# Transformer block with seven-product FFNs, rotary attention, pooling and gating

A Trainium2 kernel in Tile, and a series of changes to it. Each change is traced through the code, then its result is given.

The kernel runs a first feed-forward part, a mixing part with attention, pooling and gates, and a second feed-forward part over 1024 rows of width 1024. Large matrix products are done as seven half-size products, and each operand is split into `hi` and `lo` parts so that `three` matmuls stand for one fp32 product. PSUM is shared by two tags, `mm` and `acc`, with four banks each; SBUF rows live in the pool `keep` under `tmp`, `raw`, `h` and `gain`, and `Stream` loads weights into `raw` slots, or a place given with the piece, ahead of use. `Rows` transposes a block of rows into a PSUM bank and splits it into the operand tiles `X`, while `Entry.run` interleaves that with the first products. Tile tracks every access, places the semaphores and hands a slot on once all accesses to its tile are done.

## The inputs

The reference program's inputs, by name, type and shape:

~~~text
x: float32 [1, 1024, 1024]
ffn1_norm: float32 [1, 1024]
ffn1_w1: float32 [1, 1024, 2816]
ffn1_w3: float32 [1, 1024, 2816]
ffn1_w2: float32 [1, 2816, 1024]
mix_norm: float32 [1, 1024]
w_in: float32 [1, 1024, 4864]
w_branch_attn: float32 [1, 256, 1024]
w_branch_pool: float32 [1, 512, 1024]
pool_w: float32 [1, 4, 128, 128]
pool_scale: float32 [1, 512]
w_out: float32 [1, 1024, 1024]
ffn2_norm: float32 [1, 1024]
ffn2_w1: float32 [1, 1024, 2816]
ffn2_w3: float32 [1, 1024, 2816]
ffn2_w2: float32 [1, 2816, 1024]
final_norm: float32 [1024]
~~~

## The kernel

This version passes the check below. Parts that the changes do not touch are left out, as marked.

~~~python
import math
from contextlib import ExitStack
import numpy as np
import concourse.bass as bass
import concourse.tile as tile
from concourse import mybir
from concourse._compat import with_exitstack
F32 = mybir.dt.float32
F32R = mybir.dt.float32r
AF = mybir.ActivationFunctionType
OP = mybir.AluOpType
AX = mybir.AxisListType
P = 128
S = 1024
D = 1024
NT = S // P
KT = D // P
DFF = 2816
NFT = DFF // P
EPS = 1e-6
HALF = 512
HD = 64
SC = HD ** -0.5
GROUPS = 3
HPAIRS = 2
POOL_WINDOWS = (2, 4, 8, 16)
NEG = -1.0e30
RAW_BUFS = 7
TMP_BUFS = 3
# ... lines 30 to 36 left out
class Stream:
    def __init__(self, nc, pool):
        self.nc, self.pool = nc, pool
        self.pieces, self.tiles = [], {}
        self.depth = self.n_loaded = self.n_used = self.n_back = self.end = 0
    def load(self):
        while self.n_loaded < min(self.end, self.n_back + self.depth):
            j = self.n_loaded
            src, shape, *place = self.pieces[j]
            t = self.pool.tile([P, 1024], F32, tag="raw", bufs=RAW_BUFS, name=f"raw{j}") if not place else place[0](f"raw{j}")
            n = math.prod(shape)
            v = t[:, :n]
            if len(shape) == 2:
                v = v.rearrange("p (a c) -> p a c", a=shape[0])
            if len(shape) == 3:
                a = v.rearrange("p (a k c) -> p a k c", a=shape[0], k=shape[1])
                for k in range(shape[1]):
                    self.nc.sync.dma_start(a[:, :, k], src[:, :, k])
            else:
                self.nc.sync.dma_start(v, src)
            self.tiles[j] = v
            self.n_loaded += 1
    def get(self):
        j = self.n_used
        self.n_used += 1
        return self.tiles.pop(j)
    def back(self, n=1):
        self.n_back += n
        self.load()
NPAIR = NFT // 2
PAIRS = [slice(j, min(j + 2, NPAIR)) for j in range(0, NPAIR, 2)]
class Product:
    def __init__(self, left, right, loads, drops, to):
        self.left, self.right, self.loads, self.drops, self.to = left, right, loads, drops, to
DOWN = [
# ... lines 72 to 79 left out
MIX = []
# ... lines 81 to 85 left out
AHEAD = 4
def three(hi_lo_l, hi_lo_r):
    lh, ll = hi_lo_l
    rh, rl = hi_lo_r
    return ((lh, rh), (lh, rl), (ll, rh))
# ... lines 91 to 119 left out
):
    nc = tc.nc
    ve, ac, gp, pe = nc.vector, nc.scalar, nc.gpsimd, nc.tensor
    def sbuf(name, side="left", bufs=1):
        return tc.tile_pool(name=name, bufs=bufs, side=side, reuse_waits="tile")
# ... lines 125 to 127 left out
    psum = ctx.enter_context(tc.tile_pool(name="psum", bufs=4, space=bass.MemoryType.PSUM))
    dram = ctx.enter_context(tc.tile_pool(name="dram", bufs=1, space=bass.MemoryType.DRAM))
    def bank(tag, name):
        return psum.tile([P, HALF], F32, tag=tag, name=name)
    def tmp(name):
        return keep.tile([P, 1024], F32, tag="tmp", bufs=TMP_BUFS, name=name)
    def row(name):
        return keep.tile([P, 1024], F32, tag="raw", bufs=RAW_BUFS, name=name)
    def h_tile(name):
        return keep.tile([P, D], F32, tag="h", bufs=NT, name=name)
    consts.tile([P, 24], F32, name="pad")
    ident = consts.tile([P, P], F32, name="ident")
    ones = consts.tile([P, P], F32, name="ones")
    mhalf = consts.tile([P, 1], F32, name="mhalf")
    consts.tile([P, 32], F32, name="pad2")
# ... lines 143 to 145 left out
    h_dram = [[dram.tile([P, D], F32, name=f"h{i}_dram{t}") for t in range(NT)] for i in range(2)]
    def load_gain(src, name):
        t = keep.tile([P, D], F32, tag="gain", bufs=1, name=f"gain_{name}")
        nc.scalar.dma_start(t, src.to_broadcast([P, D]))
        return t
# ... lines 151 to 162 left out
        def qkv(hp, j):
            by = w_qkv[hp * GROUPS + n].rearrange("j p (k c) -> p j k c", k=2)
            return by[:, :, :, j * P:(j + 1) * P], (4, 2, P)
# ... lines 166 to 173 left out
    def w_o_block(kn, s):
        k, n = kn
        return w_o_by[k][:, 2 * s:2 * s + 2, n * HALF:(n + 1) * HALF], (2, HALF)
    LATE = [([(pool_w, (512,))], None, 512)] + [([(w_ab[d], (768,))], None, 768) for d in range(KT)]
# ... lines 178 to 183 left out
    late_w = [dram.tile([P, 2, late[2]], F32, name=f"late_w{i}") for i, late in enumerate(LATE)]
# ... lines 185 to 194 left out
    def squares(t, out):
        inv[t] = small.tile([P, 2], F32, tag="nst", name=f"nst_{t}")
        ac.activation(out, h[t], AF.Square, accum_out=inv[t][:, 0:1])
    def inverse(t):
        st = inv[t]
        ve.tensor_scalar(st[:, 0:1], st[:, 0:1], 1.0 / D, EPS, op0=OP.mult, op1=OP.add)
        gp.tensor_tensor(st[:, 1:2], st[:, 0:1], mhalf, op=OP.pow)
    def scaled(t, out, gain):
        ve.scalar_tensor_tensor(out, h[t], inv.pop(t)[:, 1:2], gain, op0=OP.mult, op1=OP.mult)
    def scaled_part(t, c, gain):
        ve.scalar_tensor_tensor(h[t][:, c], h[t][:, c], inv[t][:, 1:2], gain[:, c], op0=OP.mult, op1=OP.mult)
# ... lines 206 to 211 left out
    SUMS = ("t4", "b22", "b11", "t2", "b21", "t3", "t1")
    LOWS, HIGHS = slice(0, HALF), slice(HALF, S)
    def sums_of_x(pool, name, order, **kw):
        return {
            s: tuple(pool.tile([P, 4, HALF], F32R, name=f"x{part}_{s}_{name}", **kw) for part in ("hi", "lo"))
            for s in order
        }
    class Sevens:
        def __init__(self, name, X, fw, fs=None):
            self.name, self.X, self.fw, self.fs = name, X, fw, fs or fw
            self.n_lo = 0
        def half_tile(self, tag, n):
            return self.fs.tile([P, HALF], F32, tag=tag, bufs=4, name=f"{tag}_{self.name}{n}")
        def split(self, src, n, eng=None):
            w = self.fw.tile([P, 2, HALF], F32R, tag="wc", bufs=4, name=f"wc_{self.name}{n}")
            ac.activation(w[:, 0], src, AF.Copy)
            self.n_lo += 1
            eng = eng or (ve if self.n_lo % 3 == 0 else gp)
            eng.tensor_tensor(w[:, 1], src, w[:, 0].bitcast(F32), op=OP.subtract)
            return w
        def product(self, p, w, x, start=True):
            hi, lo = self.X[x]
            for k in range(4):
                r = slice(k * P, (k + 1) * P)
                for q, (a, b) in enumerate(three((w[:, 0, r], w[:, 1, r]), (hi[:, k, :], lo[:, k, :]))):
                    pe.matmul(p, a, b, start=(start and k == 0 and q == 0), stop=(k == 3 and q == 2),
                              skip_group_check=not start)
    ORDER = (1, 6, 2, 7, 5, 4, 3)
    class Quad:
        def __init__(self, sv, n):
            self.sv, self.n = sv, n
            self.a = []
            self.bank, self.w = {}, {}
        def get(self):
            r = raws.get()
            self.a += [r[:, :HALF], r[:, HALF:]]
        def operand(self, m, eng=None):
            if not self.a or (m not in (1, 2) and len(self.a) == 2):
                self.get()
            a11, a12 = self.a[:2]
            a21, a22 = self.a[2:] or (None, None)
            n, half_tile = self.n, self.sv.half_tile
            if m == 1:
                src = a11
            elif m == 2:
                src = a12
            elif m == 4:
                src = a22
            elif m == 6:
                self.s1 = half_tile("s", f"{n}1")
                ve.tensor_tensor(self.s1, a21, a22, op=OP.add)
                self.s2 = half_tile("s", f"{n}2")
                ve.tensor_tensor(self.s2, self.s1, a11, op=OP.subtract)
                src = self.s2
            elif m == 7:
                src = half_tile("s", f"{n}3")
                ve.tensor_tensor(src, a11, a21, op=OP.subtract)
            elif m == 5:
                src = self.s1
            else:
                src = half_tile("s", f"{n}4")
                ve.tensor_tensor(src, a12, self.s2, op=OP.subtract)
            self.w[m] = self.sv.split(src, f"{n}{m}", eng)
        def run(self, m, back=True):
            if m not in self.w:
                self.operand(m)
            w, n = self.w.pop(m), self.n
            x = {1: "b11", 2: "b21", 3: "b22", 4: "t4", 5: "t1", 6: "t2", 7: "t3"}[m]
            key = {1: "x", 2: "x", 5: "v", 3: "v"}.get(m, m)
            if m not in (2, 3):
                self.bank[key] = bank("mm" if key in ("x", "v") else "acc", f"u_{self.sv.name}{n}{m}")
            self.sv.product(self.bank[key], w, x, start=m not in (2, 3))
            if m == 3 and back:
                raws.back(2)
            return self.bank[key]
    class Rows:
        def __init__(self, X, what, src, t, tag="acc"):
            q = t % 4
            self.hi, self.lo = (v[:, :, q * P:(q + 1) * P] for v in X[what])
            p = bank(tag, f"x_{what}_{t}")
            self.p = p.rearrange("p (k q) -> p k q", k=4)
            for k in range(4):
                pe.transpose(self.p[:, k, :], src[:, k * P:(k + 1) * P], ident)
            ac.activation(self.hi, self.p, AF.Copy)
        def lower(self):
            ve.tensor_tensor(self.lo, self.p, self.hi.bitcast(F32), op=OP.subtract)
    class Entry:
        def __init__(self, sv, todo, low, more):
            self.sv, self.todo, self.low, self.more = sv, todo, low, more
            self.banks = {}
        def operand(self, i):
            if i < len(self.todo):
                self.todo[i][0].operand(self.todo[i][1], gp)
        def out(self, i):
            self.todo[i][2](self.todo[i][1], self.banks.pop(i))
        def product(self, i):
            self.banks[i] = self.todo[i][0].run(self.todo[i][1])
        def run(self, high, after, first=0):
            X = self.sv.X
            y = high(4, 1)
            for t in range(4, NT):
                i = first + 2 * (t - 4)
                k = i + 1
                self.product(i)
                if t + 1 < NT:
                    high(t + 1, 0)
                lo = self.low[t - 4]
                b11, b21, b12, b22 = lo[:, LOWS], lo[:, HIGHS], y[:, LOWS], y[:, HIGHS]
                s = Rows(X, "b22", b22, t)
                t1, t3 = b11, b21
                t2, t4 = (self.sv.half_tile("s", f"{n}_{t}") for n in ("t2", "t4"))
                ve.tensor_tensor(t1, b12, b11, op=OP.subtract)
                ve.tensor_tensor(t2, b22, t1, op=OP.subtract)
                ve.tensor_tensor(t4, t2, b21, op=OP.subtract)
                gp.tensor_tensor(t3, b22, b12, op=OP.subtract)
                s.lower()
                self.operand(i + 2)
                self.out(i)
                self.product(k)
                self.operand(k + 2)
                rs = [Rows(X, what, src, t) for what, src in (("t1", t1), ("t2", t2), ("t4", t4), ("t3", t3))]
                if t + 1 < NT:
                    y = high(t + 1, 1)
                for r in rs:
                    r.lower()
                self.out(k)
                after(t)
                if t >= NT - 2:
                    self.more(t - NT + 2)
    class Pair:
        def __init__(self, sv, j, sums, early=False, spare=False):
            self.sv, self.j, self.sums = sv, j, sums
            self.place_of = [h_tile if spare else tmp, h_tile if early else tmp]
            self.u2 = (lambda n: h_tile(f"u2_{n}")[:, :HALF]) if spare else (lambda n: sv.half_tile("u", n))
            self.y = []
            self.A, self.B = Quad(sv, f"{j}a"), Quad(sv, f"{j}b")
            self.u = {}
        def place(self, row, cols):
            while len(self.y) <= row:
                self.y.append(self.place_of[len(self.y)](f"y_{self.sv.name}{self.j}_{len(self.y)}"))
            return self.y[row][:, cols]
        def a(self, m):
            self.a_out(m, self.A.run(m))
        def b(self, m):
            self.b_out(m, self.B.run(m))
        def a_out(self, m, p):
            lows, highs = slice(0, HALF), slice(HALF, S)
            u2 = self.place(0, highs)
            if m == 1:
                ac.activation(u2, p, AF.Copy)
            elif m == 6:
                ve.tensor_tensor(u2, p, u2, op=OP.add)
            elif m == 2:
                ac.activation(self.place(0, lows), p, AF.Silu)
            elif m == 7:
                ve.tensor_tensor(self.place(1, lows), p, u2, op=OP.add)
            elif m == 5:
                c22 = self.place(1, highs)
                ve.tensor_tensor(c22, p, self.place(1, lows), op=OP.add)
                ac.activation(c22, c22, AF.Silu)
            elif m == 4:
                u3 = self.place(1, lows)
                ve.scalar_tensor_tensor(u3, p, -1.0, u3, op0=OP.mult, op1=OP.add)
                ac.activation(u3, u3, AF.Silu)
            else:
                ve.tensor_tensor(u2, p, u2, op=OP.add)
                ac.activation(u2, u2, AF.Silu)
        def b_out(self, m, p):
            lows, highs = slice(0, HALF), slice(HALF, S)
            u, j = self.u, self.j
            if m == 1:
                u[2] = self.u2(f"{j}2")
                ac.activation(u[2], p, AF.Copy)
            elif m == 6:
                ve.tensor_tensor(u[2], p, u[2], op=OP.add)
# ... lines 387 to 389 left out
            elif m == 7:
                u[3] = self.sv.half_tile("u", f"{j}3")
                ve.tensor_tensor(u[3], p, u[2], op=OP.add)
            elif m == 5:
                c = self.sv.half_tile("u", f"{j}4")
                ve.tensor_tensor(c, p, u[3], op=OP.add)
                d = self.place(1, highs)
# ... lines 397 to 405 left out
        def finish(self, place=None):
            for _ in self.parts(place):
                pass
        def parts(self, place=None):
            j, y = self.j, self.y
            lows, highs = slice(0, HALF), slice(HALF, S)
            a11, a21, a12, a22 = (y[0][:, lows], y[0][:, highs], y[1][:, lows], y[1][:, highs])
            def spill(m, src):
                nc.sync.dma_start(self.sums[m][j // 2][:, j % 2, :], src)
# ... lines 415 to 427 left out
            spill(0, e)
    def up(sv, sums, between, name, room, begun):
        with tc.manual_schedule():
            last = ORDER[-1]
# ... lines 432 to 495 left out
    def spilled(name):
        return [
            [dram.tile([P, js.stop - js.start, HALF], F32, name=f"gs_{name}{m}_{js.start}") for js in PAIRS]
            for m in range(7)
        ]
    class Down:
        def __init__(self, name, sums, half_tile, pair):
            self.name, self.sums, self.half_tile = name, sums, half_tile
            self.parts = pair.parts(self.place)
            self.steps = [(m, s) for m in range(len(DOWN)) for s in range(len(PAIRS))]
            self.held, self.g, self.ops, self.banks = {}, {}, {}, {}
            self.n_lo = 0
            self.right = {}
        def size(self, i):
            js = PAIRS[self.steps[i][1]]
            return js.stop - js.start
        def place(self, name):
            return self.dp.tile([P, 1024], F32, tag="sum", bufs=1, name=name)
        def load(self, i, alloc=None):
            alloc = alloc or (tmp if i > 3 else lambda n: self.dp.tile([P, 1024], F32, tag="g", bufs=2, name=n))
            m, s = self.steps[i]
            g = alloc(f"g_{self.name}{i}").rearrange("p (a c) -> p a c", a=2)[:, :self.size(i)]
            nc.sync.dma_start(g, self.sums[DOWN[m].left][s])
            self.g[i] = g
        def split(self, side, srcs, n):
            hi, lo = (
                self.dp.tile([P, 2, HALF], F32R, tag=f"{side}{part}", bufs=3, name=f"{side}{part}_{self.name}{n}")
# ... lines 523 to 571 left out
        def add(self, m, t):
            for (th, n), sign in DOWN[m].to:
                hs = h[4 * th + t][:, n * HALF:(n + 1) * HALF]
                ve.scalar_tensor_tensor(hs, self.banks[m][t], 0.5 * sign, hs, op0=OP.mult, op1=OP.add)
        def run(self, pool, after, tick=None):
            def half_tile(tag, n):
                return pool.tile([P, HALF], F32, tag=tag, bufs=4, name=f"{tag}_{self.name}{n}")
# ... lines 579 to 609 left out
    gain1 = consts.tile([P, KT], F32, name="gain1")
    warm = consts.tile([P, 1], F32, name="warm")
    cnt = consts.tile([P, 4, 16], F32, name="cnt")
    psc = consts.tile([P, 4], F32, name="psc")
    nc.scalar.dma_start(gain1, ffn1_norm)
    ac.activation(warm, mhalf, AF.Silu)
    scope = ExitStack()
    X = sums_of_x(scope.enter_context(sbuf("x1")), "f1", SUMS)
    for t in range(NT):
        h.append(h_tile(f"x{t}"))
    def load_rows(*ts):
        for t in ts:
            nc.sync.dma_start(h[t], x[t * P:(t + 1) * P, :])
    gain_row = keep.tile([P, D], F32, tag="gain", bufs=1, name="gain_ffn1")
# ... lines 624 to 626 left out
    def load_all():
        nc.scalar.dma_start(ident, c_ident)
        load_rows(0, 1, 2, 3)
        raws.depth = 2
# ... lines 631 to 639 left out
        raws.load()
    def pre_run(sv, todo, first, low):
        return Entry(sv, [(*((q.A, m, q.a_out), (q.B, m, q.b_out))[k],) for q, m in todo for k in range(2)], low,
                     lambda n: first.A.operand((6, 7)[n]))
    def begin_up1():
        load_all()
        idle = bank("mm", "idle")
        def keep_on(n):
            for _ in range(n):
                pe.matmul(idle[:, :P], ones, ones, start=True, stop=True)
        def widen(b):
            k = slice(4 * b, 4 * b + 4)
            ve.tensor_copy(columns[:, k], gain1[:, k, None].to_broadcast([P, 4, P]))
        def gains(b):
            p = bank("acc", f"gain{b}")
            for k in range(4):
                pe.transpose(p[:, k * P:(k + 1) * P], columns[:, 4 * b + k], ident)
            return p
        r = {}
        def rows(t, what, c):
            scaled_part(t, c, gain_row)
            r[t] = Rows(X, what, h[t][:, c], t)
        keep_on(12)
        widen(0)
        squares(0, square)
        widen(1)
        inverse(0)
        g = [gains(b) for b in range(2)]
        keep_on(2)
        ve.tensor_copy(gain_row[:, LOWS], g[0])
        squares(1, square)
        squares(2, square)
        rows(0, "b11", LOWS)
        inverse(1)
        keep_on(2)
        inverse(2)
        squares(3, square)
        rows(1, "b11", LOWS)
        r[0].lower()
        keep_on(3)
        rows(2, "b11", LOWS)
        inverse(3)
        r[1].lower()
        keep_on(3)
        pairs = [Pair(sv1, j, sums, True, j == 2) for j in range(3)]
        entry = pre_run(sv1, [(q, m) for m in (1, 2) for q in pairs[:2]] + [(pairs[2], m) for m in (1, 2)],
                        pairs[0], h[:4])
        entry.operand(0)
        rows(3, "b11", LOWS)
        r[2].lower()
        keep_on(2)
        r[3].lower()
        ve.tensor_copy(gain_row[:, HIGHS], g[1])
        entry.product(0)
        entry.operand(1)
        square2 = columns_tile
        squares(4, square2)
        for t in (0, 1):
            rows(t, "b21", HIGHS)
        entry.product(1)
        entry.out(0)
        entry.operand(2)
        entry.operand(3)
        inverse(4)
        r[0].lower()
        for t in (2, 3):
            rows(t, "b21", HIGHS)
            r[t - 1].lower()
        entry.product(2)
        entry.out(1)
        squares(5, square2)
        r[3].lower()
        entry.product(3)
        entry.operand(4)
        entry.out(2)
        entry.operand(5)
        entry.out(3)
        def high(t, part):
            if part == 0:
                inverse(t)
                return
            scaled(t, h[t], gain_row)
            return h[t]
# ... lines 723 to 733 left out
    def down_room(name):
        return dstack.enter_context(sbuf(f"down_{name}"))
    def room1():
        scope.close()
        X_mix.update(sums_of_x(mstack.enter_context(sbuf("xa")), "mix", ("b21", "b11")))
        return down_room("f1")
    def load_residual():
        for t in range(NT):
            h[t] = h_tile(f"h{t}")
            nc.scalar.dma_start(h[t], x[t * P:(t + 1) * P, :])
        gains_of.append(load_gain(mix_norm, "mix"))
    def load_small():
        nc.scalar.dma_start(cnt, c_cnt.to_broadcast([P, 4, 16]))
        nc.scalar.dma_start(psc, pool_scale)
# ... lines 748 to 754 left out
    qk_dram = [dram.tile([2, 2, HD, S], F32, name=f"qk{u}") for u in range(HPAIRS * GROUPS)]
    rot_dram = [[dram.tile([2, 2, 2, 16, HALF], F32, name=f"rot{u}_{n}") for n in range(2)]
                for u in range(HPAIRS * GROUPS)]
    table_dram = [dram.tile([P, 2, HALF], F32, name=f"table{g}") for g in range(GROUPS)]
    v_dram = [dram.tile([P, 2, S], F32, name=f"v{u}") for u in range(HPAIRS * GROUPS)]
    pool_dram = [dram.tile([P, 2, S], F32, name=f"pool{g}") for g in range(4)]
    gate_dram = [dram.tile([P, 2, S], F32, name=f"gate{d}") for d in range(KT)]
# ... lines 762 to 773 left out
    class Mix:
        def __init__(self, sv, q):
            self.kind, self.g, self.hp = MIX[q]
            self.q = q
            self.quad = Quad(sv, f"m{q}")
            self.order = self.g if self.kind in ("qk", "v") else 0
            self.y, self.then = [], None
        def place(self, row_, half):
            while len(self.y) <= row_:
                n = f"y_m{self.q}_{len(self.y)}"
                early = self.q < 2 and not self.y
                self.y.append(fm.tile([P, S], F32, tag="y", bufs=2, name=n) if early else h_tile(n))
            return by_tiles(self.order, self.y[row_], half)
        def out(self, m, p):
            p = from_bank(self.order, p)
            gate = self.kind == "gate"
            if m == 1:
                ac.activation(self.place(0, 1), p, AF.Copy)
            elif m == 6:
                u2 = self.place(0, 1)
                ve.tensor_tensor(u2, p, u2, op=OP.add)
            elif m == 2:
                ac.activation(self.place(0, 0), p, AF.Sigmoid if gate else AF.Copy)
            elif m == 7:
                ve.tensor_tensor(self.place(1, 0), p, self.place(0, 1), op=OP.add)
            else:
                if m == 5:
                    c = self.place(1, 1)
                    ve.tensor_tensor(c, p, self.place(1, 0), op=OP.add)
                elif m == 4:
                    c = self.place(1, 0)
                    ve.scalar_tensor_tensor(c, p, -1.0, c, op0=OP.mult, op1=OP.add)
                else:
                    c = self.place(0, 1)
                    ve.tensor_tensor(c, p, c, op=OP.add)
                if gate:
                    self.then = c
        def activate(self):
            if self.then is not None:
                ac.activation(self.then, self.then, AF.Sigmoid)
                self.then = None
        def finish(self):
            return {"qk": self.rotate, "v": self.turn, "pool": self.window, "gate": self.store}[self.kind]()
# ... lines 817 to 845 left out
        def turn(self):
            yield 1
            for hp in range(HPAIRS):
                u = hp * GROUPS + self.g
                parts = [keep.tile([P, S], F32R, tag="h", bufs=NT, name=f"v{u}_{part}") for part in range(2)]
# ... lines 851 to 862 left out
        def window(self):
            yield 1
            for a in range(2):
# ... lines 866 to 877 left out
                st = small.tile([P, 16], F32, tag="pst", name=f"pst{g}")
# ... lines 879 to 903 left out
    def load_pool_w():
        pool_w_in.append(fm.tile([P, 2, HALF], F32R, tag="y", bufs=2, name="pool_w"))
        nc.sync.dma_start(pool_w_in[0].bitcast(F32), late_w[0])
    tables = {}
    def load_table(g):
        tables[g] = keep.tile([P, 2, HALF], F32, tag="gain", bufs=1, name=f"table{g}_in")
        nc.sync.dma_start(tables[g], table_dram[g])
    def split_late(i):
# ... lines 912 to 916 left out
        if op is None:
            hi = keep.tile([P, 1024], F32R, tag="tmp", bufs=TMP_BUFS, name=f"late_hi{i}")[:, :n]
# ... lines 919 to 944 left out
    def split_ring(u, n):
        hi, lo, y = ring[u][n // 2]
        c = (LOWS, HIGHS)[n % 2]
        ac.activation(hi[:, c], y[:, c], AF.Copy)
        gp.tensor_tensor(lo[:, c], y[:, c], hi[:, c].bitcast(F32), op=OP.subtract)
    def first_ring():
        load_ring(0, lambda dt, n: keep.tile([P, S], dt, tag="h", bufs=NT, name=n))
# ... lines 952 to 955 left out
    def part_tile(name):
        return keep.tile([P, S], F32R, tag="h", bufs=NT, name=name)
    def row_part(name):
        return keep.tile([P, S], F32R, tag="raw", bufs=RAW_BUFS, name=name)
    v_of = {}
    def load_values(u, tile=part_tile):
        v_of[u] = [tile(f"v{u}_{part}_in") for part in range(2)]
        for part, v in enumerate(v_of[u]):
            nc.sync.dma_start(v.bitcast(F32), v_dram[u][:, part])
# ... lines 965 to 975 left out
    def mix_operand(k):
        if k < len(items):
            q, m = items[k]
            if q == len(mixes):
                mixes.append(Mix(svm, q))
            mixes[q].quad.operand(m, None if k > 1 else gp)
    entry = Entry(svm, [(q.quad, m, q.out) for j in (0, 2) for m in (1, 2) for q in mixes[j:j + 2]], h[:4],
                  mix_operand)
    with sbuf("steps1", "right") as pool:
        rows_y = {}
        def own_row(n):
            return pool.tile([P, D], F32, tag="row", bufs=3, name=n)
        given, wide = [], {}
        def load_rope():
            given.append(own_row("rope")[:, :768].rearrange("p (i c) -> p i c", i=GROUPS * NT))
            nc.sync.dma_start(given[0], c_rope)
        def widen(g):
            wide[g] = own_row(f"wide{g}").rearrange("p (s j t a c) -> p s j t a c", s=2, j=4, t=2, a=4)
            for s in range(2):
                for t in range(2):
                    src = given[0][:, g * NT + 4 * t:g * NT + 4 * t + 4, None, 16 * s:16 * s + 16]
                    gp.tensor_copy(wide[g][:, s, :, t], src.to_broadcast([P, 4, 4, 16]))
        def make_table(g, tag):
            tab = own_row(f"table{g}").rearrange("p (s c) -> p s c", s=2)
            for s in range(2):
                p = bank(tag, f"table{g}_{s}")
                for j in range(4):
                    pe.transpose(p[:, j * P:(j + 1) * P], wide[g][:, s, j].rearrange("p t a c -> p (t a c)"),
                                 ident)
                ac.activation(tab[:, s, :], p, AF.Copy)
            nc.scalar.dma_start(table_dram[g], tab)
        def rows_first(t, tag):
            rs = [Rows(X_mix, "b11", h[t][:, LOWS], t, tag), Rows(X_mix, "b21", h[t][:, HIGHS], t, tag)]
            for r in rs:
                r.lower()
        def after1(m, t):
            if m == len(DOWN) - 3:
                nc.sync.dma_start(h_dram[0][t], h[t])
                squares(t, own_row(f"square{t}"))
            elif m == len(DOWN) - 1:
                nc.sync.dma_start(h_dram[0][4 + t], h[4 + t])
                if t < 3:
                    rows_y[4 + t] = tmp(f"hn_mix{4 + t}")
                    squares(4 + t, rows_y[4 + t])
                if 0 < t < 3:
                    inverse(3 + t)
        def scale_in_place(t):
            scaled(t, h[t], gains_of[0])
        tasks = {
            4: [(load_rope,), (load_small,)],
            9: [(widen, 0)],
            10: [(make_table, 0, "mm")],
            15: [(widen, 1)],
            16: [(make_table, 1, "acc")],
            21: [(widen, 2)],
            22: [(make_table, 2, "mm")],
            31: [(inverse, 0)],
            32: [(inverse, 1), (scale_in_place, 0)],
            33: [(inverse, 2), (scale_in_place, 1), (rows_first, 0, "mm")],
            34: [(inverse, 3), (scale_in_place, 2), (rows_first, 1, "mm")],
            35: [(scale_in_place, 3), (rows_first, 2, "mm")],
            37: [(rows_first, 3, "acc")],
            39: [(entry.operand, 0), (entry.operand, 1)],
        }
        def tick(i):
            for f, *args in tasks.get(i, ()):
                f(*args)
# ... lines 1043 to 1045 left out
    dstack.close()
    X_mix.update(sums_of_x(mstack.enter_context(sbuf("xb")), "mix", ("b22", "t2", "t3", "t1", "t4")))
    def high_mix(t, part):
        if part == 0:
# ... lines 1050 to 1054 left out
    def after_mix(t):
        if t == 4:
            rows_y[7] = tmp("hn_mix7")
            squares(7, rows_y[7])
    with tc.manual_schedule():
# ... lines 1060 to 1062 left out
        for k in range(len(items) + 4):
# ... lines 1064 to 1086 left out
            if k == 7 * 12:
                tables.clear()
                mask = keep.tile([P, 384], F32, tag="gain", bufs=1, name="mask")
# ... lines 1090 to 1099 left out
    y_pool = [left_b.enter_context(sbuf(f"pool{g}")).tile([P, 2, S], F32R, name=f"pool_in{g}") for g in range(4)]
# ... lines 1101 to 1106 left out
    def open_w_o():
        wo_pools.append(wo.enter_context(sbuf(f"wo{len(wo_pools)}", "right")))
    def w_o_tile(i):
        w_o_parts[i] = wo_pools[i // 2 % 2].tile([P, 2, 2, HALF], F32R, tag="wo", bufs=2, name=f"w_o{i}")
        return w_o_parts[i]
    def load_w_o(i):
        w = w_o_tile(i)
        nc.sync.dma_start(w.rearrange("p q a c -> p q (a c)").bitcast(F32), late_w[late_o[divmod(i, 2)]])
    def load_block(kn, st, alloc, name):
        t = alloc(name).rearrange("p (a c) -> p a c", a=2)
        nc.sync.dma_start(t, w_o_block(kn, st)[0])
        return t
# ... lines 1119 to 1133 left out
    def load_whole(i):
        w_o_in[i] = load_block(DOWN[i // 2].right[0], i % 2, row, f"w_o_in{i}")
    def split_whole(i, eng):
        w, src = w_o_tile(i), w_o_in.pop(i)
        ac.activation(w[:, 0], src, AF.Copy)
# ... lines 1139 to 1144 left out
    N = len(slots)
    uses = [hp * GROUPS + g for hp, g, i in slots if i == 0]
    def ring_tile(dt, name):
        return rings.tile([P, S], dt, tag="ring", bufs=8, name=name)
    stats = [att_small.tile([P, GROUPS, NT, 4], F32, name=f"stats{hp}") for hp in range(HPAIRS)]
    own_stats = {}
    st_dram = [[dram.tile([S, 4], F32, name=f"st{hp}_{g}") for g in range(GROUPS)] for hp in range(HPAIRS)]
# ... lines 1152 to 1158 left out
    def send_stats(hp, g):
        for d, v in by_token(g, st_dram[hp][g], own_stats[hp, g]):
            nc.sync.dma_start(d, v)
    def get_stats(hp, g):
        for d, v in by_token(0, st_dram[hp][g], stats[hp][:, g]):
            nc.sync.dma_start(v, d)
    f_of = {}
    def make_factors(hp, eng):
        st = stats[hp]
        m, l = st[:, :, :, 0:2], st[:, :, :, 2:4]
        top = att_small.tile([P, 1, NT, 2], F32, name=f"top{hp}")
        w = att_small.tile([P, GROUPS, NT, 2], F32, name=f"w{hp}")
        f = att_small.tile([P, GROUPS, NT, 2], F32, name=f"f{hp}")
# ... lines 1172 to 1183 left out
        f_of[hp] = sums_o.tile([P, GROUPS, NT * 2, HD], F32, tag="f", bufs=1, name=f"f_of{hp}")
# ... lines 1185 to 1200 left out
    def blocks(g, i):
        return 1 if tokens(g, i)[2] is None else 2
    T = {}
# ... lines 1204 to 1215 left out
    def masked(s):
# ... lines 1217 to 1223 left out
        else:
            if i == 0:
                own_stats[hp, g] = att_small.tile([P, NT, 4], F32, name=f"own_stats{hp}_{g}")
            st = own_stats[hp, g][:, i, :]
        e = ep.tile([P, 4 * P], F32, tag="e", bufs=4, name=f"e{s}")
# ... lines 1229 to 1242 left out
    def pair(q):
        ns = [2 * blocks(*slots[s][1:]) * P for s in (2 * q, 2 * q + 1)]
        return ((2 * q, 0, ns[0]), (2 * q + 1, ns[0], ns[1])), sum(ns)
# ... lines 1246 to 1258 left out
    def split_p(q):
        tiles, n = pair(q)
        hi = a2.tile([P, 2 * HALF], F32R, tag="ehi", name=f"ehi{q}")
        lo = a2.tile([P, 2 * HALF], F32R, tag="elo", name=f"elo{q}")
# ... lines 1263 to 1289 left out
    def gather(s):
# ... lines 1291 to 1294 left out
        if i == 0:
            own[hp, g] = sums_o.tile([P, S], F32, tag="o", bufs=HPAIRS * GROUPS, name=f"o{hp}_{g}")
# ... lines 1297 to 1299 left out
    att_parts = {}
    def combine(hp, half, adds, lower):
        c = (LOWS, HIGHS)[half]
        o = [own[hp, g][:, c] for g in range(GROUPS)]
# ... lines 1304 to 1314 left out
    by_pool = [dram.tile([P, S], F32, name=f"by_pool{d}") for d in range(KT)]
    stores = []
    def load_pool(g):
        nc.sync.dma_start(y_pool[g].bitcast(F32), pool_dram[g])
# ... lines 1319 to 1347 left out
    def send():
        while stores:
            nc.sync.dma_start(*stores.pop())
    def branches():
        for n in range(2 * KT):
            yield from branch(n)
# ... lines 1354 to 1356 left out
    def load_ya(j):
        late["ya"].append((tmp if j < 3 else row)(f"ya{j}").bitcast(F32R).rearrange("p (q d c) -> p q d c", q=2, d=2))
        for d in (2 * j, 2 * j + 1):
            nc.sync.dma_start(late["ya"][j][:, :, d % 2, :].bitcast(F32), late_w[1 + d][:, :, :256])
    MERGE_AHEAD = 5
    EVENS, ODDS = range(0, KT, 2), range(1, KT, 2)
# ... lines 1363 to 1371 left out
    def merge(k):
        d, half = merges[k]
        cols = slice(half * HALF, (half + 1) * HALF)
        w = late["ya"][d // 2][:, :, d % 2]
        p = bank("mm", f"ya{k}")
        todo = [
            (a, b) for hp in range(HPAIRS)
            for a, b in three(tuple(w[:, q, hp * P:(hp + 1) * P] for q in range(2)),
                              tuple(v[:, cols] for v in att_parts[hp]))
        ]
        for j, (a, b) in enumerate(todo):
            pe.matmul(p, a, b, start=(j == 0), stop=(j == 5))
        t = merge_in.pop(k)
        ve.tensor_tensor(t[:, 0], t[:, 0], p, op=OP.mult)
        if (half, d % 2) not in merged:
            merged[half, d % 2] = late["merged"].tile([P, 4, HALF], F32, name=f"merged{half}_{d % 2}")
        gp.tensor_tensor(merged[half, d % 2][:, d // 2], t[:, 0], t[:, 1], op=OP.add)
        if k + MERGE_AHEAD < len(merges):
            load_merge(k + MERGE_AHEAD)
    def advance(gen, n=1):
        for _ in range(n):
            next(gen, None)
# ... lines 1394 to 1491 left out
    def reload(t):
        h[t] = h_tile(f"h{t}_again")
        nc.sync.dma_start(h[t], h_dram[0][t])
    sums = spilled("f2")
    def room2():
        x2.close()
        return down_room("f2")
# ... lines 1499 to 1501 left out
    LEFT = {
        0: ((0, 0), (1, 1), OP.add), 1: ((1, 0), (1, 1), OP.add), 2: ((0, 0),), 3: ((1, 1),),
        4: ((0, 0), (0, 1), OP.add), 5: ((1, 0), (0, 0), OP.subtract), 6: ((0, 1), (1, 1), OP.subtract),
    }
    STEPS = 2 * len(DOWN)
    ops, banks = {}, {}
    def scratch(n):
        return op.tile([P, D], F32, tag="sum", bufs=2, name=n)
    lefts = {}
    def sum_o(i):
# ... lines 1512 to 1515 left out
        if len(srcs) > 1:
            lefts[i] = scratch(f"o_sum{i}").rearrange("p (a c) -> p a c", a=2)
            for q in range(2):
                gp.tensor_tensor(lefts[i][:, q], srcs[0][:, q], srcs[1][:, q], op=left[2])
    def hi_o(i):
        ops[i] = tuple(op.tile([P, 2, HALF], F32R, tag=f"a{part}", bufs=3, name=f"o_{part}{i}") for part in ("hi", "lo"))
        ac.activation(ops[i][0], lefts[i], AF.Copy)
    def lo_o(i):
        hi, lo = ops[i]
        ve.tensor_tensor(lo, lefts.pop(i), hi.bitcast(F32), op=OP.subtract)
    def split_o(i):
        hi_o(i)
        lo_o(i)
    def multiply_o(i, t):
        m, st = divmod(i, 2)
        if m not in banks:
            banks[m] = [bank(("acc", "mm")[m % 2], f"wo{m}_{q}") for q in range(4)]
        w, ts = w_o_parts[i], slice(t * P, (t + 1) * P)
        for j in range(2):
            for q, (l, r) in enumerate(three(tuple(v[:, j, ts] for v in ops[i]), tuple(w[:, v, j] for v in range(2)))):
                pe.matmul(banks[m][t], l, r, start=(st == 0 and j == 0 and q == 0), stop=(st == 1 and j == 1 and q == 2))
    def add_o(m, t):
        for (th, n), sign in DOWN[m].to:
# ... lines 1539 to 1543 left out
    def step_o(i, ts=range(4)):
        for t in ts:
            multiply_o(i, t)
        if 3 in ts and (i + 3) // 2 in (2, 3, 4, 6) and i + 3 < STEPS:
            load_w_o(i + 3)
    def adds_o(m, ts):
        for t in ts:
            add_o(m, t)
    def rows_first2(t):
        return [Rows(X2, "b11", h[t][:, LOWS], t), Rows(X2, "b21", h[t][:, HIGHS], t)]
    def scaled2(t):
        scaled(t, h[t] if t < 4 else rows_y[t], gain2)
    def lower(rs):
        for r in rs:
            r.lower()
    with tc.manual_schedule():
        for k in range(6):
            merge(k)
            if k == 3:
                sum_o(0)
                sum_o(1)
                split_o(0)
            if k > 1:
                reload(k - 2)
        split_o(1)
# ... lines 1569 to 1584 left out
        for t in range(4, NT):
            reload(t)
        X2.update(sums_of_x(late["xa"], "f2", ("b21", "b11")))
        for i in range(2, STEPS - 4):
            step_o(i)
# ... lines 1590 to 1612 left out
        scaled2(2)
        scaled2(3)
        lo_o(STEPS - 1)
        step_o(STEPS - 4)
        raws.end = len(raws.pieces)
        raws.depth = 4
        raws.load()
        r = [rows_first2(t) for t in range(2)]
        step_o(STEPS - 3, range(2))
        lower(r[0])
        lower(r[1])
        r.append(rows_first2(2))
        step_o(STEPS - 3, range(2, 4))
        lower(r[2])
        r.append(rows_first2(3))
        adds_o(m - 1, range(2))
        lower(r[3])
        adds_o(m - 1, range(2, 4))
        entry2.operand(0)
        entry2.operand(1)
        for t in range(4):
            for i in (STEPS - 2, STEPS - 1):
                multiply_o(i, t)
            add_o(m, t)
            nc.sync.dma_start(h_dram[1][4 + t], h[4 + t])
            if t < 3:
# ... lines 1639 to 1646 left out
        sv2.fs = fs.enter_context(sbuf("fs2", "right"))
        X2.update(sums_of_x(x2.enter_context(sbuf("x2b")), "f2", ("t2", "t3", "t1", "t4", "b22")))
        raws.depth = 5
        raws.load()
# ... lines 1651 to 1658 left out
        def after_o(t):
            if t == 4:
                rows_y[7] = row("hn_f2_7")
                squares(7, rows_y[7])
# ... lines 1663 to 1674 left out
    def own_row(n):
        return pool.tile([P, D], F32, tag="row", bufs=2, name=n)
    def after2(m, t):
        if m != len(DOWN) - 3 and m != len(DOWN) - 1:
            return
        if m == len(DOWN) - 1:
            t += 4
        rows = slice(t * P, (t + 1) * P)
        if t < NT - 1:
            nc.sync.dma_start(out[rows, :], norm_rows(t, final_gain, "n4", own_row if t < 4 else row))
            return
        y = row("hn_last")
        st = small.tile([P, 4], F32, tag="nlast", name="nst_last")
        for j in range(2):
            c = slice(j * HALF, (j + 1) * HALF)
            ac.activation(y[:, c], h[t][:, c], AF.Square, accum_out=st[:, j:j + 1])
        ve.tensor_scalar(st[:, 0:1], st[:, 0:1], 1.0 / D, EPS, op0=OP.mult, op1=OP.add)
        ve.scalar_tensor_tensor(st[:, 2:3], st[:, 1:2], 1.0 / D, st[:, 0:1], op0=OP.mult, op1=OP.add)
        gp.tensor_tensor(st[:, 3:4], st[:, 2:3], mhalf, op=OP.pow)
        for j in range(2):
            c = slice(j * HALF, (j + 1) * HALF)
            ve.scalar_tensor_tensor(y[:, c], h[t][:, c], st[:, 3:4], final_gain[:, c],
                                    op0=OP.mult, op1=OP.mult)
            (nc.sync if j == 0 else nc.scalar).dma_start(out[rows, c], y[:, c])
    with sbuf("steps2", "right") as pool:
        raws.load()
# ... lines 1701 to 1725 left out
def _by_columns(w, first, n):
    b = w[:, first:first + n * P].reshape(KT, P, n, P)
    return np.ascontiguousarray(b.transpose(2, 1, 0, 3)).reshape(n, P, KT * P)
# ... lines 1729 to 1758 left out
_ORDER = [
# ... lines 1760 to 1763 left out
def kernel(**inputs):
# ... lines 1765 to 1769 left out
    for name in _ORDER:
        v = np.ascontiguousarray(given[name])
        arrays[f"in_{name}_dram"] = v
        args.append(nc.dram_tensor(f"in_{name}_dram", v.shape, mybir.dt.from_np(v.dtype), kind="ExternalInput").ap())
    args.append(nc.dram_tensor("out_0_dram", (S, D), F32, kind="ExternalOutput").ap())
# ... lines 1775 to 1779 left out
~~~

## The check

Each version is built for the chip and then run in the instruction-level simulator with its race detector on. The run must end, and the outputs must be finite and agree with the reference within bounds. A version can fail by a data race (a PSUM bank conflict among them), a semaphore race, a deadlock, NaN or inf, wrong values, a read of memory that it has not written, or a refusal by the build. The simulator fills memory that was never written with NaN and refuses most reads of bytes that still belong to an earlier tile. Tile gives a tile its slot at its first write; tiles of one tag take their slots in the order in which the code first writes them, while other ready work may be reordered; a deadlock over slots is found when the kernel is built.

## Change 1, to the kernel above

This one passes the check and is taken as given; some later changes start from it.

~~~diff
--- before.py
+++ after.py
@@ -295,6 +295,16 @@
             ac.activation(self.hi, self.p, AF.Copy)
         def lower(self):
             ve.tensor_tensor(self.lo, self.p, self.hi.bitcast(F32), op=OP.subtract)
+        def keep(self, dst):
+            ac.activation(dst.rearrange("p (k q) -> p k q", k=4), self.p, AF.Copy)
+    class Parts:
+        def __init__(self, X, what, src, t, eng):
+            q, self.eng = t % 4, eng
+            self.hi, self.lo = (v[:, :, q * P:(q + 1) * P] for v in X[what])
+            self.src = src.rearrange("p (k q) -> p k q", k=4)
+            ac.activation(self.hi, self.src, AF.Copy)
+        def lower(self):
+            self.eng.tensor_tensor(self.lo, self.src, self.hi.bitcast(F32), op=OP.subtract)
     class Entry:
         def __init__(self, sv, todo, low, more):
             self.sv, self.todo, self.low, self.more = sv, todo, low, more
~~~

## Change 2, on top of change 1

~~~diff
--- before.py
+++ after.py
@@ -288,7 +288,7 @@
         def __init__(self, X, what, src, t, tag="acc"):
             q = t % 4
             self.hi, self.lo = (v[:, :, q * P:(q + 1) * P] for v in X[what])
-            p = bank(tag, f"x_{what}_{t}")
+            p = self.flat = bank(tag, f"x_{what}_{t}")
             self.p = p.rearrange("p (k q) -> p k q", k=4)
             for k in range(4):
                 pe.transpose(self.p[:, k, :], src[:, k * P:(k + 1) * P], ident)
@@ -325,23 +325,27 @@
                 self.product(i)
                 if t + 1 < NT:
                     high(t + 1, 0)
-                lo = self.low[t - 4]
-                b11, b21, b12, b22 = lo[:, LOWS], lo[:, HIGHS], y[:, LOWS], y[:, HIGHS]
-                s = Rows(X, "b22", b22, t)
-                t1, t3 = b11, b21
-                t2, t4 = (self.sv.half_tile("s", f"{n}_{t}") for n in ("t2", "t4"))
-                ve.tensor_tensor(t1, b12, b11, op=OP.subtract)
-                ve.tensor_tensor(t2, b22, t1, op=OP.subtract)
-                ve.tensor_tensor(t4, t2, b21, op=OP.subtract)
-                gp.tensor_tensor(t3, b22, b12, op=OP.subtract)
-                s.lower()
+                b11, b21 = (self.low[t - 4][:, c] for c in (LOWS, HIGHS))
+                p12 = bank("acc", f"x_b12_{t}")
+                for j in range(4):
+                    c = slice(j * P, (j + 1) * P)
+                    pe.transpose(p12[:, c], y[:, c], ident)
+                s = Rows(X, "b22", y[:, HIGHS], t)
+                t1, t2 = (self.sv.half_tile("s", f"{n}_{t}") for n in ("t1", "t2"))
+                ve.tensor_tensor(t1, p12, b11, op=OP.subtract)
+                ve.tensor_tensor(t2, s.flat, t1, op=OP.subtract)
+                rs = [Parts(X, "t2", t2, t, ve)]
+                gp.tensor_tensor(b11, t2, b11, op=OP.subtract)
+                ve.tensor_tensor(b21, t2, b21, op=OP.subtract)
+                rs[0].lower()
                 self.operand(i + 2)
                 self.out(i)
                 self.product(k)
                 self.operand(k + 2)
-                rs = [Rows(X, what, src, t) for what, src in (("t1", t1), ("t2", t2), ("t4", t4), ("t3", t3))]
                 if t + 1 < NT:
                     y = high(t + 1, 1)
+                s.lower()
+                rs = [Parts(X, what, src, t, eng) for what, src, eng in (("t1", t1, ve), ("t4", b21, ve), ("t3", b11, gp))]
                 for r in rs:
                     r.lower()
                 self.out(k)
@@ -666,9 +670,9 @@
                 pe.transpose(p[:, k * P:(k + 1) * P], columns[:, 4 * b + k], ident)
             return p
         r = {}
-        def rows(t, what, c):
+        def rows(t, what, c, tag="acc"):
             scaled_part(t, c, gain_row)
-            r[t] = Rows(X, what, h[t][:, c], t)
+            r[t] = Rows(X, what, h[t][:, c], t, tag)
         keep_on(12)
         widen(0)
         squares(0, square)
@@ -695,13 +699,15 @@
         entry = pre_run(sv1, [(q, m) for m in (1, 2) for q in pairs[:2]] + [(pairs[2], m) for m in (1, 2)],
                         pairs[0], h[:4])
         entry.operand(0)
-        rows(3, "b11", LOWS)
+        rows(3, "b11", LOWS, "mm")
         r[2].lower()
         keep_on(2)
         r[3].lower()
         ve.tensor_copy(gain_row[:, HIGHS], g[1])
         entry.product(0)
         entry.operand(1)
+        for t in range(4):
+            r[t].keep(h[t][:, LOWS])
         square2 = columns_tile
         squares(4, square2)
         for t in (0, 1):
@@ -719,6 +725,8 @@
         entry.out(1)
         squares(5, square2)
         r[3].lower()
+        for t in range(4):
+            r[t].keep(h[t][:, HIGHS])
         entry.product(3)
         entry.operand(4)
         entry.out(2)
@@ -1018,6 +1026,8 @@
             rs = [Rows(X_mix, "b11", h[t][:, LOWS], t, tag), Rows(X_mix, "b21", h[t][:, HIGHS], t, tag)]
             for r in rs:
                 r.lower()
+            for r, c in zip(rs, (LOWS, HIGHS)):
+                r.keep(h[t][:, c])
         def after1(m, t):
             if m == len(DOWN) - 3:
                 nc.sync.dma_start(h_dram[0][t], h[t])
@@ -1563,9 +1573,11 @@
         return [Rows(X2, "b11", h[t][:, LOWS], t), Rows(X2, "b21", h[t][:, HIGHS], t)]
     def scaled2(t):
         scaled(t, h[t] if t < 4 else rows_y[t], gain2)
-    def lower(rs):
+    def lower(t, rs):
         for r in rs:
             r.lower()
+        for r, c in zip(rs, (LOWS, HIGHS)):
+            r.keep(h[t][:, c])
     with tc.manual_schedule():
         for k in range(6):
             merge(k)
@@ -1629,14 +1641,14 @@
         raws.load()
         r = [rows_first2(t) for t in range(2)]
         step_o(STEPS - 3, range(2))
-        lower(r[0])
-        lower(r[1])
+        lower(0, r[0])
+        lower(1, r[1])
         r.append(rows_first2(2))
         step_o(STEPS - 3, range(2, 4))
-        lower(r[2])
+        lower(2, r[2])
         r.append(rows_first2(3))
         adds_o(m - 1, range(2))
-        lower(r[3])
+        lower(3, r[3])
         adds_o(m - 1, range(2, 4))
         entry2.operand(0)
         entry2.operand(1)
~~~

The change makes `Entry.run` form its differences from transposed blocks, using `Parts` for `t1` to `t4`, and has `keep` write the transposed low rows back into `h[t]`. Two things are to be checked: whether each `acc` and `mm` bank now read by `keep` frees its slot before a later bank needs it, and whether all three entries find `b11` and `b21` transposed in `self.low`.

In `begin_up1` the `acc` banks are first written as `gain0`, `gain1`, `x_b11_0` to `x_b11_2`, then `x_b21_0` to `x_b21_3`. `gain0` is last read before row 0, so four slots carry the first five. The copy of `g[1]` and the `keep` calls on `LOWS` are written before the `b21` rows, which therefore find four slots. On `mm`, `idle`, `x_b11_3` and products 0 and 1 fill four slots. Products 2 and 3 inherit the first two, whose last accesses come earlier. In `rows_first` and `lower(t, rs)` the `keep` calls follow the `lower` calls directly, and a trip of `Entry.run` opens only `p12` and `s` on `acc`.

Each `keep` stores block k, token q of `self.p` into `h[t]` for t 0 to 3, both halves. Two entries are given `h[:4]`; for the third, `scaled2` has the low rows in `h[t]`. `p12` and `s.flat` have that same layout. So `t2 - b11` is b22 − b12, the value t3, `t2 - b21` is t4, and `Parts` fills all four of `X`.

Verdict: it passes the check.

Result: the version passed the check.

## Change 3, to the kernel above

~~~diff
--- before.py
+++ after.py
@@ -656,9 +656,9 @@
                 pe.transpose(p[:, k * P:(k + 1) * P], columns[:, 4 * b + k], ident)
             return p
         r = {}
-        def rows(t, what, c):
+        def rows(t, what, c, tag="acc"):
             scaled_part(t, c, gain_row)
-            r[t] = Rows(X, what, h[t][:, c], t)
+            r[t] = Rows(X, what, h[t][:, c], t, tag)
         keep_on(12)
         widen(0)
         squares(0, square)
@@ -685,7 +685,7 @@
         entry = pre_run(sv1, [(q, m) for m in (1, 2) for q in pairs[:2]] + [(pairs[2], m) for m in (1, 2)],
                         pairs[0], h[:4])
         entry.operand(0)
-        rows(3, "b11", LOWS)
+        rows(3, "b11", LOWS, "mm")
         r[2].lower()
         keep_on(2)
         r[3].lower()
~~~

The change gives the inner function `rows` of `begin_up1` a `tag` argument and puts the bank of `rows(3, "b11", LOWS)` under `mm` instead of `acc`. Two things are to be checked: whether the four `mm` slots serve `idle`, `x_b11_3` and the banks of `entry.product` in the order written, and whether `g[1]` keeps its `acc` bank until `gain_row[:, HIGHS]` is copied.

`mm` has four slots. Its banks are first written as `idle`, `x_b11_3`, then those of `entry.product(0)` to `entry.product(3)`, which all have m = 1. The last matmul into `idle` is in the `keep_on(2)` after `r[2].lower()`. `x_b11_3` is read by the copy to `self.hi` and by `r[3].lower()`. All of these are written before `entry.product(0)`, and none waits for a product. Products 0 and 1 take the third and fourth slots; products 2 and 3 take those that `idle` and `x_b11_3` give back.

On `acc` the order is now `gain0`, `gain1`, `x_b11_0`, `x_b11_1`, `x_b11_2`, `x_b21_0`. The fifth bank can inherit from `gain0`, last read by the copy to `gain_row[:, LOWS]` before row 0. `gain1` holds its slot until `ve.tensor_copy(gain_row[:, HIGHS], g[1])` has read it, and `x_b21_0` is written after that copy. The new tag moves only the place of one bank, so the values stay and both tags advance.

Verdict: it passes the check.

Result: the version passed the check.

## Change 4, on top of change 1

~~~diff
--- before.py
+++ after.py
@@ -339,9 +339,10 @@
                 self.out(i)
                 self.product(k)
                 self.operand(k + 2)
-                rs = [Rows(X, what, src, t) for what, src in (("t1", t1), ("t2", t2), ("t4", t4), ("t3", t3))]
                 if t + 1 < NT:
                     y = high(t + 1, 1)
+                s.lower()
+                rs = [Parts(X, what, src, t, eng) for what, src, eng in (("t1", t1, ve), ("t4", b21, ve), ("t3", b11, gp))]
                 for r in rs:
                     r.lower()
                 self.out(k)
@@ -702,6 +703,8 @@
         ve.tensor_copy(gain_row[:, HIGHS], g[1])
         entry.product(0)
         entry.operand(1)
+        for t in range(4):
+            r[t].keep(h[t][:, LOWS])
         square2 = columns_tile
         squares(4, square2)
         for t in (0, 1):
~~~

The change replaces the four late `Rows` in `Entry.run` by a second `s.lower()` and three `Parts`, and copies the `b11` banks into `h[t][:, LOWS]` with `keep` in `begin_up1`. Two things are to be checked: whether `Parts` gives every one of `t1` to `t4` in `X` its own transposed value, and whether `rows(3, "b11", LOWS)` can get an `acc` slot while earlier banks await `keep`.

`t1, t3 = b11, b21` still stands, so after the subtractions `b11` holds t1 and `b21` holds t3. The three `Parts` copy `b11` to both `"t1"` and `"t3"`, and `b21` to `"t4"`, all without a transpose; nothing writes `"t2"`, which m = 6 multiplies. That is a fault, but it lies in `Entry.run`, behind the `b11` rows of `begin_up1`, so the slots stop the build first.

`acc` has four slots. `gain0` is released by the copy to `gain_row[:, LOWS]`. Then `gain1`, `x_b11_0`, `x_b11_1` and `x_b11_2` hold all four, and `rows(3, "b11", LOWS)` asks for a fifth bank. The three row banks wait for `r[t].keep(h[t][:, LOWS])`, written on ScalarE after row 3's `ac.activation(self.hi, self.p, AF.Copy)`. `gain1` waits for the copy to `gain_row[:, HIGHS]`, written on VectorE after `r[3].lower()`. `begin_up1` is called under `with tc.manual_schedule():`, and the Trainium skill's PSUM page makes both queues strict FIFO. Both leading instructions read `x_b11_3`, whose transposes need the slot. No bank can be freed.

Verdict: it deadlocks.

Result: the version deadlocked.

~~~text
DeadlockException: Deadlock detected!
Tile raw6_533 (needed by I-534, InstDMACopy from kernel.py::56) is waiting for a slot of tag 'h' of pool 'keep' (bufs=8); all of that tag's slots are held by x0_132, x1_133, x2_134, x3_135, x4_136, x5_137, x6_138, x7_139.
Tile gain_mix_3122 (needed by I-3123, InstDMACopy from kernel.py::149) is waiting for a slot of tag 'gain' of pool 'keep' (bufs=1); all of that tag's slots are held by gain_ffn1_140.
Tile raw9_751 (needed by I-752, InstDMACopy from kernel.py::56) is waiting for a slot of tag 'raw' of pool 'keep' (bufs=7); all of that tag's slots are held by raw0_195, raw1_197, raw2_200, raw3_203, raw4_207, raw5_209, raw8_749.
[cut]
~~~
